# A change to a kernel

A Trainium2 kernel in Tile. Each change is traced through the code before it is run; then its result is given, and at the end why.

## The inputs

From the reference program:

~~~python
D_MODEL = 1024
BATCH = 1
SEQ = 256
DEPTH = 1
CHUNK = 64
CONV_K = 4
GDN_HEADS = D_MODEL // 128
GDN_DK = 128
GDN_DV = 128
GDN_QK = GDN_HEADS * GDN_DK
GDN_V = GDN_HEADS * GDN_DV
GDN_CONV_CH = 2 * GDN_QK + GDN_V
SSD_P = 64
SSD_HEADS = D_MODEL // SSD_P
SSD_G = 2
SSD_N = 128
SSD_INNER = SSD_HEADS * SSD_P
SSD_BC = SSD_G * SSD_N
SSD_CONV_CH = SSD_INNER + 2 * SSD_BC
MIX_WIDTH = GDN_V + SSD_INNER
IN_WIDTH = GDN_CONV_CH + GDN_V + 2 * GDN_HEADS + SSD_INNER + SSD_CONV_CH + SSD_HEADS
N_EXPERTS = 32
TOP_K = 4
D_FF = D_MODEL
SWIGLU_ALPHA = 1.702
SWIGLU_LIMIT = 7.0
EXPERT_BLOCK = 128
EPS = 1e-6
kernel_name = "hybrid_gdn_ssd_moe_adaln_block"
_first_inputs = setup_inputs
_narrow_inputs = setup_inputs
~~~

The reference program's inputs, by name, type and shape:

~~~text
x: float32 [1, 256, 1024]
c: float32 [1, 1024]
ada_w: float32 [1, 1024, 6144]
ada_b: float32 [1, 6144]
norm1_g: float32 [1, 1024]
norm2_g: float32 [1, 1024]
w_in: float32 [1, 1024, 6688]
gdn_conv_w: float32 [1, 4, 3072]
gdn_a_log: float32 [1, 8]
gdn_dt_bias: float32 [1, 8]
gdn_norm_g: float32 [1, 128]
ssd_conv_w: float32 [1, 4, 1536]
ssd_conv_b: float32 [1, 1536]
ssd_a_log: float32 [1, 16]
ssd_dt_bias: float32 [1, 16]
ssd_d: float32 [1, 16]
ssd_norm_g: float32 [1, 1024]
w_out: float32 [1, 2048, 1024]
router_w: float32 [1, 1024, 32]
router_b: float32 [1, 32]
moe_w_gu: float32 [1, 32, 1024, 2048]
moe_b_gu: float32 [1, 32, 2048]
moe_w_down: float32 [1, 32, 1024, 1024]
moe_b_down: float32 [1, 32, 1024]
final_g: float32 [1024]
~~~

## The kernel

This version passes the check below. Parts that the changes do not touch are left out, as marked.

~~~python
from contextlib import ExitStack, nullcontext
import concourse.bass as bass
import concourse.tile as tile
from concourse import mybir
from concourse._compat import with_exitstack
import concourse._compat as _compat
def _warn_once_fixed(msg, *args, **kwargs):
    pass
_compat.warn_once_per_call_stack = _warn_once_fixed
_compat.log.warn_once_per_call_stack = _warn_once_fixed
try:
    import concourse.bass as _b
    _b.log.warn_once_per_call_stack = _warn_once_fixed
except Exception:
    pass
FT = mybir.dt.float32
I32 = mybir.dt.int32
BF = mybir.dt.bfloat16
FR = mybir.dt.float32r
AF = mybir.ActivationFunctionType
OP = mybir.AluOpType
PSUM = bass.MemoryType.PSUM
AX = mybir.AxisListType
D = 1024
KT = D // 128
SEQ = 256
NH = 8
NS = 16
NE = 32
EPS = 1e-6
CAP = 64
XCAP = 32
XMAX = (SEQ - CAP) // XCAP
RING = 8
SLOTS = ("w5", "w6", "w7", "w0", "w1", "g", "odd", "c", "hT", "s2", "s1", "even", "xd", "s3", "w2", "w3", "w4", "yh",
         "yl", "xT")
@with_exitstack
def trunk_kernel(ctx: ExitStack, tc: tile.TileContext, x, c, ada_w, ada_b, norm1_g, norm2_g, w_in,
# ... lines 39 to 42 left out
    V, S, T, G = nc.vector, nc.scalar, nc.tensor, nc.gpsimd
    dbg = dbg or {}
    def dump(name, ap):
        if name in dbg:
            nc.gpsimd.dma_start(dbg[name], ap)
    const = ctx.enter_context(tc.tile_pool(name="const", bufs=1))
    ring = ctx.enter_context(tc.tile_pool(name="ring", bufs=1, reuse_waits="tile"))
    front = ExitStack()
    gd = front.enter_context(tc.tile_pool(name="gdn", bufs=1))
    fr = front.enter_context(tc.tile_pool(name="front", bufs=1))
    fc = front.enter_context(tc.tile_pool(name="frontc", bufs=1))
    ps = front.enter_context(tc.tile_pool(name="psum", bufs=1, space=PSUM))
    ps2 = front.enter_context(tc.tile_pool(name="psum2", bufs=1, space=PSUM))
    def slot(tag, name, dt=FT, size=2048):
        return ring.tile([128, size], dt, name=name, tag=tag, bufs=1)
    last_load = [None]
    def load(src, shape, tag, chain=False, steps=1):
        w = slot(tag, "w")
        n = 1
# ... lines 62 to 74 left out
    W = {}
    def fetch(n):
        while len(W) < min(n, len(seq)):
            e, i = seq[len(W)]
            src = gu_src[:, e, i] if i < 8 else dn_src[:, e, 2 * i - 16:2 * i - 14]
            W[e, i] = load(src, [2 * D] if i < 8 else [2, D], SLOTS[len(W) % len(SLOTS)], True,
                           2 if len(W) == len(seq) - 1 else 1)
    def pmm():
        return ps2.tile([128, 512], FT, name="mm", tag="mm", bufs=2)
    def pg():
        return ps.tile([128, 512], FT, name="g", tag="g", bufs=4)
    def piv():
        return ps2.tile([128, 2, 512], FT, name="iv", tag="iv", bufs=1)
    def ts(t):
        return slice(t * 128, t * 128 + 128)
    crows = fc.tile([8, 128], FT)
    nc.sync.dma_start(crows, c.rearrange("o (a p) -> (o a) p", p=128))
    ROW = {}
    def load_rows(tile_, col0, queue, what):
        r = 0
        for name, ap, n in what:
            queue.dma_start(tile_[r:r + n], ap.rearrange("o (a p) -> (o a) p", p=128))
            ROW[name] = col0 + r
            r += n
    rows = fc.tile([56, 128], FT)
    load_rows(rows, 0, nc.sync, (("n1", norm1_g, 8), ("ab", ada_b, 48)))
    xt = const.tile([128, 2, D], FT)
# ... lines 102 to 107 left out
    def part(tag, off, shape):
        if tag not in parts:
            parts[tag] = slot(tag, "t_" + tag)
        n = 1
        for d in shape:
            n *= d
        v = parts[tag][:, off:off + n]
        names = "abcd"[:len(shape)]
        return v if len(shape) == 1 else v.rearrange("p (" + " ".join(names) + ") -> p " + " ".join(names),
                                                     **{k: d for k, d in zip(names[1:], shape[1:])})
    BC = part("s3", 0, [4, SEQ])
    nth = {}
    def turn(name, n=2):
        nth[name] = (nth.get(name, -1) + 1) % n
        return nth[name]
    taken = [0]
    def tmp(n, dt=FT):
        taken[0] += n
        v = scratch[:, taken[0] - n:taken[0]]
        return v if dt is FT else v.bitcast(dt)
# ... lines 128 to 133 left out
    rows2 = fc.tile([48, 128], FT)
    load_rows(rows2, 64, nc.gpsimd, (("n2", norm2_g, 8), ("scb", ssd_conv_b, 12), ("sng", ssd_norm_g, 8),
                                     ("gng", gdn_norm_g, 1)))
    wbd = fc.tile([128, KT, 32], FT)
    nc.gpsimd.dma_start(wbd[:, :, 0:16], w_in[:, :, 4096:4112].rearrange("o (k p) n -> p (o k) n", p=128))
    nc.gpsimd.dma_start(wbd[:, :, 16:32], w_in[:, :, 6672:6688].rearrange("o (k p) n -> p (o k) n", p=128))
    prow = fc.tile([1, 96], FT)
    r0 = 0
    PR = {}
# ... lines 143 to 151 left out
    rw = fc.tile([128, KT, NE], FT)
    nc.gpsimd.dma_start(rw, router_w.rearrange("o (k p) e -> p (o k) e", p=128))
    g1b = fc.tile([128, D], FT)
    g2p = {cap: const.tile([128, D * cap // 128], FT, name=f"g2p{cap}") for cap in (CAP, XCAP)}
    ident = const.tile([128, 128], FT)
    V.tensor_scalar(ident, ji, 0.0, None, op0=OP.is_equal)
    incl = fc.tile([128, 128], FT)
    V.tensor_scalar(incl, ji, 0.0, None, op0=OP.is_ge)
    after_r = fc.tile([128, 128], FR, name="after")
    V.tensor_scalar(after_r, ji, 0.0, None, op0=OP.is_lt)
    after = after_r.bitcast(FT)
    before = fc.tile([128, 128], FT)
    V.tensor_scalar(before, ji, 0.0, None, op0=OP.is_gt)
    ones_r = fc.tile([128, 128], FR, name="ones")
    V.tensor_scalar(ones_r, ji, 0.0, 1.0, op0=OP.mult, op1=OP.add)
    ones = ones_r.bitcast(FT)
    half_r = fc.tile([128, 2, 128], FR, name="half")
# ... lines 169 to 173 left out
    colc = fc.tile([128, 4], FT)
# ... lines 175 to 178 left out
    quarter = fc.tile([128, 128], FT)
# ... lines 180 to 183 left out
    V.tensor_scalar(s64, pcol_i, 63, None, op0=OP.bitwise_and)
    x64 = tmp(64, I32)
    V.tensor_tensor(x64, l64, s64, op=OP.bitwise_xor)
    l64f = const.tile([128, 64], FT)
# ... lines 188 to 192 left out
    incl64 = fc.tile([128, 64], FT)
    V.tensor_tensor(incl64, l64f, s64f, op=OP.is_ge)
    id64 = fc.tile([128, 64], FT)
    V.tensor_tensor(id64, l64f, s64f, op=OP.is_equal)
    lt64 = tmp(64)
    V.tensor_tensor(lt64, l64f, s64f, op=OP.is_lt)
    after_br = fc.tile([128, 128], FR, name="afterb")
    V.tensor_scalar(after_br, ones, 0.0, None, op0=OP.mult)
# ... lines 201 to 205 left out
    for b in (1, 2, 4, 8, 16, 32):
        V.tensor_scalar(lvl, x64f, float(b), None, op0=OP.is_ge)
        m = fc.tile([128, 64], FT, name=f"mls{b}")
        V.scalar_tensor_tensor(m, x64f, float(2 * b), lvl, op0=OP.is_lt, op1=OP.mult)
        mls[b] = m
        if b == 1:
            m1sl = fc.tile([128, 64], FT)
            V.tensor_tensor(m1sl, m, incl64, op=OP.mult)
        V.tensor_tensor(m, m, lt64, op=OP.mult)
    def rsqrt(v, shape, pool, name):
        y = pool.tile(shape, FT, name=name + "y")
        t = pool.tile(shape, FT, name=name + "t")
        yi = y.bitcast(I32)
        V.tensor_scalar(yi, v.bitcast(I32), 1, None, op0=OP.logical_shift_right)
        V.tensor_scalar(yi, yi, -1.0, float(0x5F3759DF), op0=OP.mult, op1=OP.add)
        for it in range(3):
            V.tensor_tensor(t, y, y, op=OP.mult)
            V.scalar_tensor_tensor(t, t, -0.5, v, op0=OP.mult, op1=OP.mult)
            V.scalar_tensor_tensor(y, t, 1.5, y, op0=OP.add, op1=OP.mult)
        return y
    cact = fc.tile([128, KT], FT)
    cth = fc.tile([128, KT], FT)
# ... lines 228 to 231 left out
    V.tensor_scalar(cact, cact, 0.5, None, op0=OP.mult)
    cols = fc.tile([128, 128], FT)
    def to_cols(r, n, c0):
        p = pg()
        T.transpose(p[:, :n], r[:n], ident[:n, :n])
        V.tensor_copy(cols[:, c0:c0 + n], p[:, :n])
    to_cols(rows, 56, 0)
    def col(name, n):
        return cols[:, ROW[name]:ROW[name] + n]
    A1 = fc.tile([128, KT], FT)
    sh1 = fc.tile([128, KT], FT)
    A2 = const.tile([128, KT], FT)
    sh2 = const.tile([128, KT], FT)
    def run_all(gen):
        for _ in gen:
            pass
    units, issued, done, oacc, free = [], [0], [0], [], set()
    class Job:
        def __init__(self, unit, i):
            self.unit, self.i = unit, i
        def mm(self, part):
            self.unit.mm(self, part)
            if part and self.i:
                self.unit.release()
        def post(self):
            self.unit.post(self)
    class Win:
        def __init__(self, c0, *use):
            self.c0, self.use = c0, use
            self.jobs = [Job(self, i) for i in range(2)]
        def load(self):
            self.w = load(win_src[:, :, self.c0:self.c0 + 256], [KT, 256], self.tag, self in loads[:10])
        def release(self):
            self.w = None
            issue(self.tag)
        def mm(self, job, part):
            if part == 0:
                job.p = pmm()[:, :SEQ]
            self.mm_k(job, range(part * KT // 2, (part + 1) * KT // 2))
        def mm_k(self, job, ks):
            for k in ks:
                T.matmul(job.p, self.w[:, k, ts(job.i)], hT[:, k], start=(k == 0), stop=(k == KT - 1))
        def post(self, job):
            self.use[job.i](job.p)
    class Ada:
        def __init__(self, c0, finish):
            self.c0, self.finish = c0, finish
            self.jobs = []
        def load(self):
            self.w = load(ada_src[:, :, self.c0:self.c0 + 256], [KT, 256], self.tag, self in loads[:10])
# ... lines 282 to 305 left out
    def ada_cols(u, dst):
        p = pg()
        for i in range(2):
            last = T.matmul(p[:, i:i + 1], u.a[:, ts(i)], u.over[:, 0:1], start=True, stop=True)
        V.tensor_tensor(dst, p[:, 0:2], col("ab", 48)[:, u.c0 // 128:u.c0 // 128 + 2], op=OP.add)
        return last
    def ada_rows(u, dst):
        p = pg()
        for i in range(2):
            T.matmul(p[:, :256], ones_r, u.parts[:, i], start=(i == 0), stop=(i == 1))
        for d, r in dst:
            V.tensor_tensor(d, d, p[r, :256], op=OP.add)
    class Wout:
        def __init__(self, nn, kp):
            self.nn, self.kp = nn, kp
            self.jobs = [Job(self, i) for i in range(2)]
        def load(self):
            self.w = load(wout_src[:, 4 * self.kp:4 * self.kp + 4, self.nn * 512:self.nn * 512 + 512], [4, 512], self.tag, True)
        def release(self):
            self.w = None
            issue(self.tag)
        def mm(self, job, t):
            k0 = 4 * self.kp + 2 * job.i
            if k0 == 0 and t == 0:
                if self.nn:
                    oacc.append([pmm(), pmm()])
                else:
                    p2 = piv()
                    oacc.append([p2[:, 0], p2[:, 1]])
            for i in range(2):
                k = k0 + i
                T.matmul(oacc[self.nn][t], ys[self.kp][:, k % 4, ts(t)], self.w[:, 2 * job.i + i], start=(k == 0),
                         stop=(k == 15))
        def post(self, job):
            if self.kp == 3 and job.i == 1:
                residual(self.nn)
    class Early:
        def __init__(self, tag):
            self.tag = tag
        def load(self):
            fetch(len(W) + 1)
    def issue(tag):
        free.add(tag)
        while issued[0] < len(loads) and loads[issued[0]].tag in free:
            u = loads[issued[0]]
            free.remove(u.tag)
            issued[0] += 1
            u.load()
    def fill():
        todo, sums, late = None, [], []
        jobs = [j for u in units[KT + 2:] if not isinstance(u, Early) for j in (u.jobs or [u])]
        n = 4
        def between():
            if sums:
                try:
                    next(sums[0][0])
                except StopIteration:
                    late.append([1, sums.pop(0)[1]])
# ... lines 364 to 385 left out
        todo()
    def finish_ada(kind, c0, dst):
        u = Ada(c0, None)
        u.rows = kind is ada_rows
        u.finish = lambda: kind(u, dst)
        return u
# ... lines 392 to 397 left out
    for j in range(4):
        dst = []
        for cap in (CAP, XCAP):
# ... lines 401 to 403 left out
        pieces.append(finish_ada(ada_rows, 5 * D + 256 * j, dst))
    def conv(p, wc, bias, dst):
        acc = part("c", 1024 + turn("cacc") * SEQ, [SEQ])
        S.activation(acc, p, AF.Identity, bias=(0.0 if bias is None else bias), scale=wc(3))
        for s in (1, 2, 3):
            V.scalar_tensor_tensor(acc[:, s:], p[:, :SEQ - s], wc(3 - s), acc[:, s:], op0=OP.mult, op1=OP.add)
        th = part("c", 512 + turn("cth") * SEQ, [SEQ])
        S.activation(th, acc, AF.Tanh)
        if len(dst.shape) == 3:
            th, acc = (v.rearrange("p (c l) -> p c l", l=64) for v in (th, acc))
        V.scalar_tensor_tensor(dst, th, 1.0, acc, op0=OP.add, op1=OP.mult)
    def gate2(p, dst):
        th = part("c", 512 + turn("cth") * SEQ, [SEQ])
        S.activation(th, p, AF.Tanh, scale=0.5)
        if len(dst.shape) == 3:
            th, p = (v.rearrange("p (c l) -> p c l", l=64) for v in (th, p))
        V.scalar_tensor_tensor(dst, th, 1.0, p, op0=OP.add, op1=OP.mult)
    held = {}
    def hold(key, make):
        if key not in held:
            held[key] = make()
        return held[key]
    def pair_tile(pr, name):
        return part(("even", "odd")[pr % 2], ("kT", "qT", "vT", "zp").index(name) * 512, [4, 2, 64])
    def gdn_win(pr, kind):
        base = {"kT": 1024, "qT": 0, "vT": 2048, "zp": 3072}[kind]
        def use(hp):
            ct = (base + 256 * pr) // 128 + hp
            def f(p):
                dst = pair_tile(pr, kind)[:, :, hp]
                if kind == "zp":
                    gate2(p, dst)
                else:
                    conv(p, lambda j: cwg[:, j * 24 + ct:j * 24 + ct + 1], None, dst)
            return f
        return Win(base + 256 * pr, use(0), use(1))
    def ssd_win(c0, dst):
        def use(i):
            ct = (c0 - 5136) // 128 + i
            return lambda p: conv(p, lambda j: cws[:, j * 12 + ct:j * 12 + ct + 1], cbs[:, ct:ct + 1], dst(i))
        return Win(c0, use(0), use(1))
    def gate_tile(qd):
        return part("even", (3, 2, 0, 1)[qd] * 512, [2, SEQ])
    def ssd_gate(qd):
        def use(i):
            return lambda p: gate2(p, gate_tile(qd)[:, i])
        return Win(4112 + 256 * qd, use(0), use(1))
    def xT_(i):
        return hold("xT", lambda: slot("xT", "xT").rearrange("p (i m) -> p i m", i=8))[:, i]
# ... lines 453 to 475 left out
    ss1 = fc.tile([128, 2], FT)
# ... lines 477 to 510 left out
    cwg = fc.tile([128, 96], FT)
# ... lines 512 to 514 left out
    cws = fc.tile([128, 48], FT)
# ... lines 516 to 518 left out
    cbs = fc.tile([128, 12], FT)
    V.tensor_scalar(cbs, col("scb", 12), 0.5, None, op0=OP.mult)
    gng = fc.tile([128, 1], FT)
    V.tensor_scalar(gng, col("gng", 1), 0.5, None, op0=OP.mult)
    sng = fc.tile([128, 8], FT)
    V.tensor_scalar(sng, col("sng", 8), 0.5, None, op0=OP.mult)
    pb = fc.tile([128, 96], FT)
# ... lines 526 to 528 left out
    def halves(dst, src):
        sv = src.rearrange("p (i h) -> p i h", h=2)
        V.tensor_copy(dst[0:64], sv[0:64, :, 0])
        V.tensor_copy(dst[64:128], sv[64:128, :, 1])
    alh = fc.tile([128, 4], FT)
    halves(alh, pb[:, PR["al"]])
    dbh = fc.tile([128, 4], FT)
    halves(dbh, pb[:, PR["db"]])
    dcol = fc.tile([128, 8], FT)
    halves(dcol, pb[:, PR["sd"]])
    nal = fc.tile([128, 4], FT)
    S.activation(nal, alh, AF.Exp)
    V.tensor_scalar(nal, nal, -1.0, None, op0=OP.mult)
    nals = fc.tile([128, 16], FT)
# ... lines 543 to 548 left out
    bd = fr.tile([32, 4, 2, 64], FT, name="bd", tag="rot", bufs=3)
# ... lines 550 to 554 left out
    sp = fc.tile([128, 48], FT)
    beta = fc.tile([128, 4, 4], FT)
# ... lines 557 to 566 left out
    S.activation(beta, beta, AF.Exp, scale=-1.0)
    V.tensor_scalar(beta, beta, 1.0, None, op0=OP.add)
    V.reciprocal(beta, beta)
    ab_ = fc.tile([128, 48], FT)
    V.scalar_tensor_tensor(ab_, sp, -1.0, sp, op0=OP.mult, op1=OP.max)
    ee = fc.tile([128, 48], FT)
    S.activation(ee, ab_, AF.Exp, scale=-1.0)
    s1 = fc.tile([128, 48], FT)
    V.tensor_scalar(s1, ee, 2.0, None, op0=OP.add)
    V.reciprocal(s1, s1)
    V.tensor_tensor(s1, s1, ee, op=OP.mult)
    s2 = fc.tile([128, 48], FT)
    V.tensor_tensor(s2, s1, s1, op=OP.mult)
    pl = fc.tile([128, 48], FT)
# ... lines 581 to 583 left out
    V.scalar_tensor_tensor(pl, pl, 2.0, s1, op0=OP.add, op1=OP.mult)
    V.scalar_tensor_tensor(sp, sp, 0.0, pl, op0=OP.max, op1=OP.add)
    gg = fc.tile([128, 4, 4], FT)
# ... lines 587 to 589 left out
    sa = fc.tile([128, 2, 16], FT)
    V.tensor_tensor(sa, dtt, nals[:, None, :].to_broadcast([128, 2, 16]), op=OP.mult)
    gg2 = fc.tile([128, 2, 4, 4], FR)
    sa2 = fc.tile([128, 2, 2, 16], FR)
    for v2, v in ((gg2, gg), (sa2, sa)):
        V.tensor_copy(v2[:, 0], v)
        ins = V.tensor_tensor(v2[:, 1], v, v2[:, 0], op=OP.subtract)
# ... lines 597 to 600 left out
    kd = fc.tile([128, 4, 4], FT)
    cd = fc.tile([128, 2, 4, 4], FT)
    dec0 = fc.tile([128, 16], FT)
# ... lines 604 to 619 left out
    def bc64(m):
        return m[:, None, :].to_broadcast([128, 4, 64])
    def c4(v):
        return v.rearrange("p (c l) -> p c l", c=4)
    def gdn_pair(pr):
# ... lines 625 to 631 left out
        S.activation(qsq, qT, AF.Square, scale=128 * EPS ** 0.5)
# ... lines 633 to 639 left out
        DT = part("g", 512, [4, 64])
        S.activation(DT, c4(pd[:, :256]), AF.Exp)
        V.tensor_tensor(DT, DT, bc64(incl64), op=OP.mult)
        kk = gd.tile([128, 4], FT, name="kk", bufs=2)
        V.tensor_scalar(kk, pd[:, 256:260], EPS, None, op0=OP.add)
        rk = rsqrt(kk, [128, 4], gd, "rk")
        rinv = gd.tile([128, 4], FT, name="rinv", bufs=2)
        V.tensor_tensor(rinv, kk, rk, op=OP.mult)
        aa = gd.tile([128, 4], FT, name="aa", bufs=2)
        V.tensor_tensor(aa, rk, rk, op=OP.mult)
# ... lines 650 to 652 left out
        def scores(p, r):
            for ch in range(4):
                for hp in range(2):
                    T.matmul(p[hp * 64:hp * 64 + 64, ch * 64:ch * 64 + 64], kT[:, ch, hp], r[:, ch, hp],
                             start=True, stop=True)
# ... lines 658 to 660 left out
        N = part("s3", 1024, [4, 64])
        V.tensor_tensor(N, c4(p[:, 0:256]), aD, op=OP.mult)
        N1 = part("g", 1024, [4, 64])
        V.tensor_tensor(N1, N, bc64(m1sl), op=OP.mult)
        Q = Qb[pr % 2]
        eg = fr.tile([128, 4, 2, 64], FT, name="eg", tag="rot", bufs=3)
# ... lines 667 to 697 left out
        extra = side()
        def each(f):
            for i in range(2):
                for bank, hp in ((0, 0), (1, 1), (0, 1), (1, 0)):
                    f(bank, 2 * bank + i, slice(hp * 64, hp * 64 + 64), i)
        XZ = part("s2", 0, [2, 2, 2, 64])
# ... lines 704 to 711 left out
        for b in (2, 4, 8, 16, 32):
            Y = part("g", 1024, [4, 64])
# ... lines 714 to 739 left out
        for ch in range(4):
            if ch:
# ... lines 742 to 744 left out
                R = part("g", 1664 + ch % 2 * 128, [128])
                V.tensor_tensor(R, Vr[:, ch], p[:, :128], op=OP.subtract)
                yield
            else:
                R = Vr[:, 0]
            p = pg()
            T.matmul(p[:, :128], Zb[:, ch], R, start=True, stop=True)
            vt = part("s1", 1536 + ch % 2 * 128, [128])
            S.activation(vt, p[:, :128], AF.Copy, scale=aa[:, ch:ch + 1])
            yield
            if ch < 3:
# ... lines 756 to 760 left out
                if ch:
                    for hp in range(2):
                        V.scalar_tensor_tensor(S2[:, hp], St[:, hp], cd[:, hp, ch, pr:pr + 1],
                                               pS[:, hp, :128], op0=OP.mult, op1=OP.add)
                else:
                    V.tensor_copy(S2, pS[:, :, :128])
            T.matmul(pO[:, ts(ch)], vt, Q[:, ch], start=True, stop=(ch == 0))
            if ch:
                for hp in range(2):
                    T.matmul(pO[:, ch * 128 + hp * 64:ch * 128 + hp * 64 + 64], St[:, hp], qT[:, ch, hp],
                             start=False, stop=(hp == 1))
            yield
            if ch < 3:
                St = S2
        osq = fr.tile([128, 4, 128], FT, name="osq", tag="rot", bufs=3)
# ... lines 776 to 781 left out
        vv = gd.tile([128, 4], FT, name="vv", bufs=2)
# ... lines 783 to 795 left out
    def run(gen, upto, steps):
        left = 2 * (upto - done[0])
        owed = 0.0
        for _ in gen:
            owed += left / steps
            while owed >= 1:
                next(filler, None)
                owed -= 1
        while done[0] < upto:
            next(filler)
        next(filler, None)
    bias3 = const.tile([96, 3 * D], BF)
    bf = tmp(D)[:96]
    chores = []
    def gate_chore(dst, c0):
        chores.append(lambda: nc.sync.dma_start(dst, ada_b[:, c0:c0 + dst.shape[1]].to_broadcast(list(dst.shape))))
    def bias_load(i, src):
        chores.append(lambda: nc.sync.dma_start(bf[32 * i:32 * i + 32], src))
    def bias_part(j):
        def f():
            bp = fr.tile([96, D], BF, name=f"bias{j}", tag="rot", bufs=3)
            V.tensor_copy(bp, bf)
            if j < 2:
                V.tensor_tensor(bf, bf, bp, op=OP.subtract)
            for i in range(3):
                nc.scalar.dma_start(bias3[32 * j:32 * j + 32, i * D:i * D + D], bp[32 * i:32 * i + 32])
        chores.append(f)
# ... lines 823 to 825 left out
    n = 0
    for cap, g in g2p.items():
        for i in range(128 // cap):
            gate_chore(g[i * cap:i * cap + cap], 5 * D + i * D * cap // 128)
            if n < 3:
                bias_part(n)
# ... lines 832 to 839 left out
    def ssd():
# ... lines 841 to 845 left out
        CB = part("s1", 0, [4, 128])
# ... lines 847 to 864 left out
        for g in range(2):
            hs_ = slice(8 * g, 8 * g + 8)
            xe = fr.tile([128, 8, 64], FT, name="xe", tag="rot", bufs=3)
            V.tensor_tensor(xe, xd[:, 0, hs_], dec0[:, hs_][:, :, None].to_broadcast([128, 8, 64]), op=OP.mult)
            p = pg()
            T.matmul(p, Bt[:, g], xe.rearrange("p h d -> p (h d)"), start=True, stop=True)
            S.activation(hst[g], p, AF.Copy)
            yield
        pn = pg()
        def make_ra(qd, t):
            r = [fr.tile([128, 512], FR, name="ra", tag="rot", bufs=3) for i in range(2)]
            for i, E in enumerate((V, G)):
                E.tensor_tensor(c4(r[i]), incl[:, None, :].to_broadcast([128, 4, 128]),
                                sa2[:, i, t, 4 * qd:4 * qd + 4][:, :, None].to_broadcast([128, 4, 128]), op=OP.mult)
            return r
        ras = make_ra(0, 0)
        yield
        for qd in range(4):
# ... lines 883 to 924 left out
            if qd % 2:
# ... lines 926 to 930 left out
                s4 = gd.tile([128, 2], FT, name="s4")
# ... lines 932 to 947 left out
    fetch(len(W) + 5)
    V.scalar_tensor_tensor(A2, A2, 1.0, col("n2", 8), op0=OP.add, op1=OP.mult)
    rwA = fc.tile([128, KT, NE], FT)
    V.tensor_tensor(rwA, rw, A2[:, :, None].to_broadcast([128, KT, NE]), op=OP.mult)
    p = pg()
    for k in range(KT):
        T.matmul(p[:NE, 0:1], rw[:, k], sh2[:, k:k + 1], start=(k == 0), stop=(k == KT - 1))
    ccol = fc.tile([NE, 1], FT)
    V.tensor_copy(ccol, p[:NE, 0:1])
    crow = fc.tile([128, NE], FT)
    def router_row():
        p = pg()
        T.transpose(p[:, :NE], ccol.to_broadcast([NE, 128]), ident[:NE, :NE])
        V.tensor_tensor(crow, p[:, :NE], pb[:, PR["rb"]], op=OP.add)
    dump("g1b", g1b)
    dump("A2", A2)
    id3 = const.tile([96, NE], BF)
    for j in range(3):
        V.tensor_copy(id3[32 * j:32 * j + 32], ident[0:NE, 0:NE])
    slots = {}
    for cap in (CAP, XCAP):
        slots[cap] = const.tile([128, 128], FT, name=f"slots{cap}")
        for i in range(128 // cap):
            V.tensor_scalar(slots[cap][:, i * cap:i * cap + cap], l64f[:, :cap], 1.0, None, op0=OP.add)
    odd = const.tile([128, 2], FT, name="odd")
    for i in range(4):
        V.memset(odd[32 * i:32 * i + 32, i % 2:i % 2 + 1], 1.0)
        V.memset(odd[32 * i:32 * i + 32, 1 - i % 2:2 - i % 2], 0.0)
    ss2 = fc.tile([128, 2, 4], FT)
    late = {}
    def residual(n):
        ns = slice(n * 512, (n + 1) * 512)
        if not late:
            late["x1T"] = slot("xT", "x1T").rearrange("p (k m) -> p k m", k=KT)
            late["plg"] = pg()
        x1T, plg = late["x1T"], late["plg"]
        for t in range(2):
            o = fr.tile([128, 512], FT, name="otmp", tag="rot", bufs=3)
            for c in (slice(0, 256), slice(256, 512)):
                nc_ = slice(n * 512 + c.start, n * 512 + c.stop)
                V.tensor_tensor(o[:, c], oacc[n][t][:, c], g1b[:, nc_], op=OP.mult)
                V.tensor_tensor(xt[:, t, nc_], xt[:, t, nc_], o[:, c], op=OP.add)
                i = 2 * n + c.start // 256
                S.activation(o[:, c], xt[:, t, nc_], AF.Square, accum_out=ss2[:, t, i:i + 1])
            p = pg()
            for i in range(4):
                T.transpose(p[:, ts(i)], xt[:, t, n * 512 + i * 128:n * 512 + (i + 1) * 128], ident)
            S.activation(x1T[:, 4 * n:4 * n + 4, ts(t)], c4(p), AF.Copy)
            for k in range(4 * n, 4 * n + 4):
                late["last"] = T.matmul(plg[:, n * 64 + t * 32:n * 64 + t * 32 + 32], x1T[:, k, ts(t)], rwA[:, k],
                                        start=(k == 4 * n), stop=(k == 4 * n + 3))
    run(ssd(), 62, 26)
    fetch(len(W) + 4)
    for _ in filler:
        pass
    plg = late["plg"]
    dump("x1", xt)
    s2s = fc.tile([128, 2], FT)
    V.tensor_reduce(s2s, ss2, op=OP.add, axis=AX.X)
    V.tensor_scalar(s2s, s2s, 1.0 / D, EPS, op0=OP.mult, op1=OP.add)
    rs2 = rsqrt(s2s, [128, 2], const, "n2s")
    def rt(name, n=NE, pool=fc):
        return pool.tile([128, 2, n], FT, name=name)
# ... lines 1011 to 1015 left out
    m8 = fc.tile([128, 2, 8], FT)
    for t in range(2):
        V.max(m8[:, t], lg[:, t])
    thr = m8[:, :, 3:4].to_broadcast([128, 2, NE])
    gt = rt("gt", pool=const)
    V.tensor_tensor(gt, lg, m8[:, :, 0:1].to_broadcast([128, 2, NE]), op=OP.subtract)
    S.activation(gt, gt, AF.Exp)
    sel = rt("sel")
    V.tensor_tensor(sel, lg, thr, op=OP.is_gt)
    ngt = fc.tile([128, 2], FT)
    V.tensor_reduce(ngt, sel, op=OP.add, axis=AX.X)
    eqs = rt("eqs")
    V.tensor_tensor(eqs, lg, thr, op=OP.is_equal)
    eq = rt("eq")
    V.tensor_copy(eq, eqs)
    V.tensor_tensor(eq[:, :, 0:1], eq[:, :, 0:1], ngt[:, :, None], op=OP.add)
    cum = rt("cum")
    for t in range(2):
        V.tensor_tensor_scan(cum[:, t], ones[:, :NE], eq[:, t], 0.0, op0=OP.mult, op1=OP.add)
    V.scalar_tensor_tensor(eqs, cum, 4.0, eqs, op0=OP.is_le, op1=OP.mult)
    V.tensor_tensor(sel, sel, eqs, op=OP.add)
    p = pg()
    for t in range(2):
        T.matmul(p[0:32, 64:96], ones[:, 0:32], sel[:, t], start=(t == 0), stop=(t == 1))
    T.matmul(p[:, 0:32], before, sel[:, 0], start=True, stop=True)
    T.matmul(p[:, 32:64], before, sel[:, 1], start=True, stop=False)
    posm = T.matmul(p[:, 32:64], ones, sel[:, 0], start=False, stop=True)
    nmax = fc.tile([1, 1], FT)
    V.tensor_reduce(nmax, p[0:1, 64:96], op=OP.max, axis=AX.X)
    nblk = fc.tile([1, NE + 1], I32)
    V.tensor_scalar(nblk[:, :NE], p[0:1, 64:96], float(CAP), float(XCAP - 1 - CAP), op0=OP.max, op1=OP.add)
    V.tensor_scalar(nblk[:, NE:], nmax, float(CAP), float(XCAP - 1 - CAP), op0=OP.max, op1=OP.add)
    xblk = const.tile([1, NE + 2], I32)
    V.tensor_scalar(xblk[:, :NE + 1], nblk, XCAP.bit_length() - 1, None, op0=OP.arith_shift_right)
    V.tensor_scalar(xblk[:, NE + 1:], xblk[:, NE:NE + 1], 1.0, None, op0=OP.subtract)
    V.tensor_tensor(xblk[:, NE + 1:], xblk[:, NE + 1:], xblk[:, NE - 1:NE], op=OP.max)
    pos = rt("pos", pool=const)
    V.scalar_tensor_tensor(pos, p[:, :64].rearrange("p (t e) -> p t e", t=2), 1.0, sel, op0=OP.add, op1=OP.mult)
    V.tensor_tensor(gt, gt, sel, op=OP.mult)
    den = fc.tile([128, 2], FT)
    V.tensor_reduce(den, gt, op=OP.add, axis=AX.X)
    V.reciprocal(den, den)
    V.tensor_tensor(gt, gt, den[:, :, None].to_broadcast([128, 2, NE]), op=OP.mult)
    dump("lg", lg)
    dump("gt", gt)
    dump("pos", pos)
    front.close()
    mk = ctx.enter_context(tc.tile_pool(name="moe", bufs=2, reuse_waits="tile"))
    pm = ctx.enter_context(tc.tile_pool(name="pmoe", bufs=1, space=PSUM, reuse_waits="tile"))
    pa = ctx.enter_context(tc.tile_pool(name="pacc", bufs=1, space=PSUM, reuse_waits="tile"))
    pacc = [pa.tile([128, 2, 512], FT, name=f"acc{t}") for t in range(2)]
    def pw(tag="pw"):
        return pm.tile([128, 512], FT, name=tag, tag=tag)
    class Block:
        def __init__(self, weights, pick, cap=CAP):
            self.w, self.id, self.cap = weights, pick, cap
            self.parts = 128 // cap
            self.wid = D // self.parts
            self.nt = self.wid // 128
        def rows(self, j):
            return slice(j * self.cap, (j + 1) * self.cap)
        def cols(self, j):
            return slice(j * self.wid, (j + 1) * self.wid)
        def pick(self, pcol, gcol):
            self.P = mk.tile([128, 2, CAP], FT, name="P")[:, :, :self.cap]
            self.PG = mk.tile([128, 2, 128], FT, name="PG")
            sl = slots[self.cap]
            for t in range(2):
                V.tensor_scalar(self.P[:, t], sl[:, :self.cap], pcol(t), rs2[:, t:t + 1], op0=OP.is_equal, op1=OP.mult)
            for t in range(2):
                V.tensor_scalar(self.PG[:, t], sl, pcol(t), gcol(t), op0=OP.is_equal, op1=OP.mult)
        def gather(self):
            p = pw()
            for t in range(2):
                for h in range(self.parts):
                    T.matmul(p[self.rows(h), :self.wid], self.P[:, t], xt[:, t, self.cols(h)],
                             start=(t == 0), stop=(t == 1))
            self.xg = mk.tile([128, 512], FT, name="xg", tag="ye", bufs=1)[:, :self.wid]
            S.activation(self.xg, p[:, :self.wid], AF.Copy)
        def features(self):
            p = pw()
            nt, cap = self.nt, self.cap
            for i in range(nt):
                T.transpose(p[:, ts(i)], self.xg[:, ts(i)], ident)
            self.xe = xe = mk.tile([128, KT, cap], FT, name=f"xe{cap}", bufs=1)
            for k in range(KT):
                c0 = k % nt * 128 + k // nt * cap
                V.tensor_scalar(xe[:, k], p[:, c0:c0 + cap], A2[:, k:k + 1], sh2[:, k:k + 1], op0=OP.mult, op1=OP.add)
            p = pw("pU")
            for t in range(2):
                T.transpose(p[:, ts(t)], self.PG[:, t], ident)
            pt = p[:, :256].rearrange("p (t m) -> p t m", t=2)
            if self.parts == 2:
                QT = mk.tile([128, 2, 128], FR, name="QT", bufs=3)
                V.tensor_scalar(QT, pt, 0.0, None, op0=OP.is_gt)
                self.QT = [QT, QT]
            else:
                self.QT = [mk.tile([128, 2, 128], FR, name=f"QT{i}", bufs=1) for i in range(2)]
                for i in range(2):
                    V.tensor_scalar(self.QT[i], pt, 0.0, odd[:, i:i + 1], op0=OP.is_gt, op1=OP.mult)
            self.gs = mk.tile([128, 1], FT, name=f"gs{cap}", bufs=2 if cap == CAP else 1)
            V.tensor_reduce(self.gs, p[:, :256], op=OP.add, axis=AX.X)
        def gate_up(self):
            wid = self.wid
            self.pG = pw("pG")[:, :wid]
            self.pU = pw("pU")[:, :wid]
            idcol = self.id.to_broadcast([96, self.cap])
            def hid(v, o, j):
                return v[:, o:o + D].rearrange("p (q a r) -> p a q r", a=self.parts, r=self.nt)[:, j]
            quads = [(pp[self.rows(j)].rearrange("p (q r) -> p q r", r=self.nt), o, j)
                     for pp, o in ((self.pG, 0), (self.pU, D)) for j in range(self.parts)]
            for dst, o, j in quads:
                T.matmul(dst, idcol, hid(bias3, o, j), start=True, stop=False)
            for k in range(KT):
                for dst, o, j in quads:
                    self.last = T.matmul(dst, self.xe[:, k], hid(self.w(k), o, j), start=False, stop=(k == KT - 1))
        def swiglu(self):
            self.ga = ga = mk.tile([128, 512], FT, name="ga", bufs=1)[:, :self.wid]
            V.tensor_scalar(ga, self.pG, 7.0, None, op0=OP.min)
            th = mk.tile([128, 512], FT, name="th", bufs=1)[:, :self.wid]
            S.activation(th, ga, AF.Tanh, scale=0.851)
            up = mk.tile([128, 512], FT, name="up", bufs=1)[:, :self.wid]
            V.tensor_scalar(up, self.pU, 7.0, -7.0, op0=OP.min, op1=OP.max)
            V.scalar_tensor_tensor(ga, th, 1.0, ga, op0=OP.add, op1=OP.mult)
            V.scalar_tensor_tensor(ga, up, 1.0, ga, op0=OP.add, op1=OP.mult)
        def hidden(self):
            p = pw("pG")
            for i in range(self.nt):
                T.transpose(p[:, ts(i)], self.ga.rearrange("p (q r) -> p r q", r=self.nt)[:, i], ident)
            self.hT = mk.tile([128, 4, 128], FT, name="hTe", bufs=1)[:, :self.nt]
            S.activation(self.hT, p[:, :self.wid].rearrange("p (i m) -> p i m", i=self.nt), AF.Copy, scale=0.5)
        def down(self):
            wid = self.wid
            self.pY = pY = pw("pY" if self.cap == CAP else "pw")[:, :wid]
            idcol = self.id.to_broadcast([96, self.cap])
            for n in range(self.parts):
                T.matmul(pY[self.rows(n)], idcol, bias3[:, 2 * D + n * wid:2 * D + (n + 1) * wid],
                         start=True, stop=False)
            for k in range(KT):
                for n in range(self.parts):
                    T.matmul(pY[self.rows(n)], self.hT[:, k % self.nt, self.rows(k // self.nt)],
                             self.w(8 + k // 2)[:, k % 2, self.cols(n)], start=False, stop=(k == KT - 1))
        def result(self, steps=1):
            wid = self.wid
            ye = mk.tile([128, 512], FT, name="ye", tag="ye", bufs=1)[:, :wid]
            self.yh = mk.tile([128, 512], FR, name="yh", bufs=1)[:, :wid]
            self.yl = mk.tile([128, 512], FR, name="yl", bufs=1)[:, :wid]
            for i in range(steps):
                c = slice(i * wid // steps, (i + 1) * wid // steps)
                V.scalar_tensor_tensor(ye[:, c], self.pY[:, c], self.gs, g2p[self.cap][:, c], op0=OP.mult, op1=OP.mult)
                S.activation(self.yh[:, c], ye[:, c], AF.Copy)
                V.tensor_tensor(self.yl[:, c], ye[:, c], self.yh[:, c], op=OP.subtract)
        def scatter(self, steps=1):
            w = self.wid // steps
            for t in range(2):
                for i in range(steps):
                    for n in range(self.parts):
                        c = n * self.wid
                        half_ = slice(c // 512 * 64, c // 512 * 64 + 64)
                        dst = pacc[t][:, c // 512, c % 512 + i * w:c % 512 + (i + 1) * w]
                        for part in (self.yh, self.yl):
                            T.matmul(dst, self.QT[n % 2][half_, t], part[half_, i * w:(i + 1) * w], start=False,
                                     stop=part is self.yl, skip_group_check=True)
    GROUP = 4
    def extra_blocks(e):
        n = min(e + GROUP, NE)
        return nc.values_load_multi_w_load_instructions(xblk[0:1, e:n + 2 * (n == NE)], min_val=0, max_val=XMAX)
    fetch(len(SLOTS))
    for (n, t), after in zip(((0, 0), (0, 1), (1, 0), (1, 1)), (late["last"], late["last"], posm, posm)):
        with tc.issue_after(after.ins):
            T.matmul(pacc[t][:, n], ident, xt[:, t, n * 512:n * 512 + 512], start=True, stop=True)
    def block(e):
        return Block(lambda i: W[e, i], id3[:, e:e + 1])
    def extra_block(weights, pick, pcol, gcol):
        blk = Block(weights, pick, XCAP)
        blk.pick(pcol, gcol)
        blk.gather()
        blk.features()
        blk.gate_up()
        blk.swiglu()
        blk.hidden()
        blk.down()
        blk.result()
        blk.scatter()
    def extra(e):
        pc = mk.tile([128, 2, 1], FT, name="pc")
        V.tensor_scalar(pc, pos[:, :, e:e + 1], float(CAP), None, op0=OP.subtract)
        extra_block(lambda i: W[e, i], id3[:, e:e + 1], lambda t: pc[:, t], lambda t: gt[:, t, e:e + 1])
    def rest():
        tags = [t for t in SLOTS if t not in {SLOTS[n % len(SLOTS)] for n in range(len(seq) - 12, len(seq))}]
        with tc.For_i(0, NE) as e:
            nx = nc.values_load(xblk[0:1, bass.ds(e, 1)], min_val=0, max_val=XMAX)
            pc = mk.tile([128, 2, 1], FT, name="pc")
            V.tensor_copy(pc, pos[:, :, bass.ds(e, 1)])
            V.tensor_scalar(pc, pc, float(CAP), None, op0=OP.subtract)
            gc = mk.tile([128, 2, 1], FT, name="gc", bufs=1)
            V.tensor_copy(gc, gt[:, :, bass.ds(e, 1)])
            ic = mk.tile([96, 1], BF, name="ic", bufs=1)
            V.tensor_copy(ic, id3[:, bass.ds(e, 1)])
            with tc.For_i(1, nx):
                V.tensor_scalar(pc, pc, float(XCAP), None, op0=OP.subtract)
                ws = {}
                def weights(i):
                    if i not in ws:
                        if i < 8:
                            ws[i] = load(gu_src[:, bass.ds(e, 1), i].rearrange("p o n -> p (o n)"), [2 * D], tags[i])
                        else:
                            ws[i] = load(dn_src[:, bass.ds(e, 1), 2 * i - 16:2 * i - 14]
                                         .rearrange("p o k n -> p (o k) n"), [2, D], tags[i - 8])
                    return ws[i]
                extra_block(weights, ic, lambda t: pc[:, t], lambda t: gc[:, t])
    with tc.issue_after(late["last"].ins):
        tc.mark_branch_hint_location("more0", engines=[nc.tensor.engine])
    cur = block(0)
    cur.pick(lambda t: pos[:, t, 0:1], lambda t: gt[:, t, 0:1])
    cur.gather()
    cur.features()
    prev = None
    for e in range(n_static):
        fetch(12 * e + len(SLOTS))
        nxt = block(e + 1) if e + 1 < n_static else None
        if nxt:
            nxt.pick(lambda t: pos[:, t, e + 1:e + 2], lambda t: gt[:, t, e + 1:e + 2])
        if e % GROUP == 0:
            nxs = extra_blocks(e)[1]
        with tc.If(nxs[e % GROUP if nxt else -1] > 0, label=f"more{e}", preferred_fallthrough_block=True):
            if nxt:
                extra(e)
            else:
                with tc.If(nxs[e % GROUP] > 0):
                    extra(e)
                with tc.If(nxs[-2] > 1):
                    rest()
        if not nxt:
            fgb = slot(SLOTS[4], "fgb")[:, :D]
            nc.sync.dma_start(fgb, final_g.rearrange("(o d) -> o d", o=1).to_broadcast([128, D]))
        if prev:
            prev.result()
        cur.gate_up()
        cur.swiglu()
        if nxt:
            with tc.issue_after(cur.last.ins):
                tc.mark_branch_hint_location(f"more{e + 1}", engines=[nc.tensor.engine])
        if prev:
            with tc.issue_after(cur.last.ins):
                prev.scatter()
        if nxt:
            with tc.issue_after(cur.last.ins):
                nxt.gather()
        cur.hidden()
        if nxt:
            nxt.features()
        cur.down()
        prev = cur
        cur = nxt
    if prev:
        prev.result(2)
# ... lines 1273 to 1277 left out
    for t in range(2):
        ss = mk.tile([128, 1], FT, name=f"fss{t}", bufs=1)
        S.activation(junk, acc[t], AF.Square, accum_out=ss)
        V.tensor_scalar(ss, ss, 1.0 / D, EPS, op0=OP.mult, op1=OP.add)
        rf.append(rsqrt(ss, [128, 1], mk, f"rf{t}"))
    for t in range(2):
        o = slot(SLOTS[6 + t], "o")[:, :D]
# ... lines 1285 to 1288 left out
_INS = ['x', 'c', 'ada_w', 'ada_b', 'norm1_g', 'norm2_g', 'w_in', 'gdn_conv_w', 'gdn_a_log', 'gdn_dt_bias',
        'gdn_norm_g', 'ssd_conv_w', 'ssd_conv_b', 'ssd_a_log', 'ssd_dt_bias', 'ssd_d', 'ssd_norm_g', 'w_out',
        'router_w', 'router_b', 'moe_w_gu', 'moe_b_gu', 'moe_w_down', 'moe_b_down', 'final_g']
_OUTS = [((1, 256, 1024), 'float32')]
def kernel(**inputs):
    import numpy as _np
    import concourse.bacc as _bacc
    from concourse.bass_utils import run_bass_kernel_spmd as _run
    nc = _bacc.Bacc("TRN2", target_bir_lowering=False, num_devices=1)
    arrays, args = {}, []
    for name in _INS:
        a = _np.ascontiguousarray(inputs[name])
        arrays[f"in_{name}_dram"] = a
        args.append(nc.dram_tensor(f"in_{name}_dram", a.shape, mybir.dt.from_np(a.dtype), kind="ExternalInput").ap())
    for i, (shape, dtype) in enumerate(_OUTS):
        dt = mybir.dt.from_np(_np.dtype(dtype))
        args.append(nc.dram_tensor(f"out_{i}_dram", shape, dt, kind="ExternalOutput").ap())
    with tile.TileContext(nc) as tc:
        trunk_kernel(tc, *args)
    r = _run(nc, [arrays], core_ids=[0])
    return r.results[0]["out_0_dram"]
~~~

## The check

Each version is built for the chip and then run in the instruction-level simulator with its race detector on. The run must end, and the outputs must be finite and agree with the reference within bounds. A version can fail by a data race, a semaphore race, a deadlock, NaN or inf, wrong values, a read of memory that it has not written, or a refusal by the build. The simulator fills memory that was never written with NaN and refuses most reads of bytes that still belong to an earlier tile. Tile gives a tile its slot at its first write; tiles of one tag take their slots in the order in which the code first writes them, while other ready work may be reordered; a deadlock over slots is found when the kernel is built. The race detector takes semaphore waits and drains, with what follows from them, as order. Queue order serves between TensorE's matmuls and transposes, except in the row-tile case below; on another engine it does not order a compute instruction's write after an earlier compute instruction's read, whatever the distance. It also counts as data races, when nothing orders them, two engines on one PSUM bank and 32-partition quadrant, reads included; two matmuls from different row tiles of one tiling mode into one bank and quadrant; and two Pool instructions in which different Q7 cores both read or both write the same 16 partitions, the cores being counted from each operand's start partition. A wait on an engine's compute instruction covers its earlier compute instructions. Most reads of SBUF or PSUM bytes last written under another tensor's name are refused, padding included.

## Change 1, to the kernel above

~~~diff
--- before.py
+++ after.py
@@ -1035,22 +1035,16 @@
     V.scalar_tensor_tensor(eqs, cum, 4.0, eqs, op0=OP.is_le, op1=OP.mult)
     V.tensor_tensor(sel, sel, eqs, op=OP.add)
     p = pg()
-    for t in range(2):
-        T.matmul(p[0:32, 64:96], ones[:, 0:32], sel[:, t], start=(t == 0), stop=(t == 1))
     T.matmul(p[:, 0:32], before, sel[:, 0], start=True, stop=True)
     T.matmul(p[:, 32:64], before, sel[:, 1], start=True, stop=False)
     posm = T.matmul(p[:, 32:64], ones, sel[:, 0], start=False, stop=True)
-    nmax = fc.tile([1, 1], FT)
-    V.tensor_reduce(nmax, p[0:1, 64:96], op=OP.max, axis=AX.X)
-    nblk = fc.tile([1, NE + 1], I32)
-    V.tensor_scalar(nblk[:, :NE], p[0:1, 64:96], float(CAP), float(XCAP - 1 - CAP), op0=OP.max, op1=OP.add)
-    V.tensor_scalar(nblk[:, NE:], nmax, float(CAP), float(XCAP - 1 - CAP), op0=OP.max, op1=OP.add)
-    xblk = const.tile([1, NE + 2], I32)
-    V.tensor_scalar(xblk[:, :NE + 1], nblk, XCAP.bit_length() - 1, None, op0=OP.arith_shift_right)
-    V.tensor_scalar(xblk[:, NE + 1:], xblk[:, NE:NE + 1], 1.0, None, op0=OP.subtract)
-    V.tensor_tensor(xblk[:, NE + 1:], xblk[:, NE + 1:], xblk[:, NE - 1:NE], op=OP.max)
+    with tc.issue_after(posm.ins):
+        for t in range(2):
+            T.matmul(p[0:32, 64:96], ones[:, 0:32], sel[:, t], start=(t == 0), stop=(t == 1))
     pos = rt("pos", pool=const)
     V.scalar_tensor_tensor(pos, p[:, :64].rearrange("p (t e) -> p t e", t=2), 1.0, sel, op0=OP.add, op1=OP.mult)
+    count = const.tile([1, NE], FT)
+    V.tensor_copy(count, p[0:1, 64:96])
     V.tensor_tensor(gt, gt, sel, op=OP.mult)
     den = fc.tile([128, 2], FT)
     V.tensor_reduce(den, gt, op=OP.add, axis=AX.X)
@@ -1083,13 +1077,13 @@
             for t in range(2):
                 V.tensor_scalar(self.P[:, t], sl[:, :self.cap], pcol(t), rs2[:, t:t + 1], op0=OP.is_equal, op1=OP.mult)
             for t in range(2):
-                V.tensor_scalar(self.PG[:, t], sl, pcol(t), gcol(t), op0=OP.is_equal, op1=OP.mult)
+                self.picked = V.tensor_scalar(self.PG[:, t], sl, pcol(t), gcol(t), op0=OP.is_equal, op1=OP.mult)
         def gather(self):
             p = pw()
             for t in range(2):
                 for h in range(self.parts):
-                    T.matmul(p[self.rows(h), :self.wid], self.P[:, t], xt[:, t, self.cols(h)],
-                             start=(t == 0), stop=(t == 1))
+                    self.gathered = T.matmul(p[self.rows(h), :self.wid], self.P[:, t], xt[:, t, self.cols(h)],
+                                             start=(t == 0), stop=(t == 1))
             self.xg = mk.tile([128, 512], FT, name="xg", tag="ye", bufs=1)[:, :self.wid]
             S.activation(self.xg, p[:, :self.wid], AF.Copy)
         def features(self):
@@ -1181,9 +1175,11 @@
         n = min(e + GROUP, NE)
         return nc.values_load_multi_w_load_instructions(xblk[0:1, e:n + 2 * (n == NE)], min_val=0, max_val=XMAX)
     fetch(len(SLOTS))
-    for (n, t), after in zip(((0, 0), (0, 1), (1, 0), (1, 1)), (late["last"], late["last"], posm, posm)):
+    def residual_start(n, t, after):
         with tc.issue_after(after.ins):
             T.matmul(pacc[t][:, n], ident, xt[:, t, n * 512:n * 512 + 512], start=True, stop=True)
+    for n, t, behind in ((0, 0, late["last"]), (0, 1, late["last"]), (1, 0, posm)):
+        residual_start(n, t, behind)
     def block(e):
         return Block(lambda i: W[e, i], id3[:, e:e + 1])
     def extra_block(weights, pick, pcol, gcol):
@@ -1229,6 +1225,20 @@
     cur = block(0)
     cur.pick(lambda t: pos[:, t, 0:1], lambda t: gt[:, t, 0:1])
     cur.gather()
+    residual_start(1, 1, cur.gathered)
+    nmax = mk.tile([1, 1], FT, name="nmax", bufs=1)
+    nblk = mk.tile([1, NE + 1], I32, name="nblk", bufs=1)
+    xblk = const.tile([1, NE + 2], I32)
+    with tc.issue_after(cur.picked.ins):
+        V.tensor_reduce(nmax, count, op=OP.max, axis=AX.X)
+        V.tensor_scalar(nblk[:, :NE], count, float(CAP), float(XCAP - 1 - CAP), op0=OP.max, op1=OP.add)
+        V.tensor_scalar(nblk[:, NE:], nmax, float(CAP), float(XCAP - 1 - CAP), op0=OP.max, op1=OP.add)
+        V.tensor_scalar(xblk[:, :NE + 1], nblk, XCAP.bit_length() - 1, None, op0=OP.arith_shift_right)
+        V.tensor_scalar(xblk[:, NE + 1:], xblk[:, NE:NE + 1], 1.0, None, op0=OP.subtract)
+        V.tensor_tensor(xblk[:, NE + 1:], xblk[:, NE + 1:], xblk[:, NE - 1:NE], op=OP.max)
+    nxs = extra_blocks(0)[1]
+    with tc.If(nxs[0] > 0, label="more0", preferred_fallthrough_block=True):
+        extra(0)
     cur.features()
     prev = None
     for e in range(n_static):
@@ -1236,16 +1246,17 @@
         nxt = block(e + 1) if e + 1 < n_static else None
         if nxt:
             nxt.pick(lambda t: pos[:, t, e + 1:e + 2], lambda t: gt[:, t, e + 1:e + 2])
-        if e % GROUP == 0:
+        if e and e % GROUP == 0:
             nxs = extra_blocks(e)[1]
-        with tc.If(nxs[e % GROUP if nxt else -1] > 0, label=f"more{e}", preferred_fallthrough_block=True):
-            if nxt:
-                extra(e)
-            else:
-                with tc.If(nxs[e % GROUP] > 0):
+        if e:
+            with tc.If(nxs[e % GROUP if nxt else -1] > 0, label=f"more{e}", preferred_fallthrough_block=True):
+                if nxt:
                     extra(e)
-                with tc.If(nxs[-2] > 1):
-                    rest()
+                else:
+                    with tc.If(nxs[e % GROUP] > 0):
+                        extra(e)
+                    with tc.If(nxs[-2] > 1):
+                        rest()
         if not nxt:
             fgb = slot(SLOTS[4], "fgb")[:, :D]
             nc.sync.dma_start(fgb, final_g.rearrange("(o d) -> o d", o=1).to_broadcast([128, D]))
~~~

### Trace

Step 1. The diff, in order.
- Routing: the count matmuls into `p[0:32, 64:96]` move behind `posm`. The `nmax`/`nblk`/`xblk` chain leaves this place. A new `count` tile, const, [1, 32] FT, is copied from `p[0:1, 64:96]`.
- `pick` and `gather`: handles `self.picked` and `self.gathered` are kept.
- `residual_start`: banks (0,0), (0,1) and (1,0) start as before; (1,1) moves after `cur.gather()`, behind `cur.gathered`.
- Before the loop: `nmax`, `nblk` (mk, bufs=1), `xblk` (const), the V chain, `extra_blocks(0)`, then the If "more0" with `extra(0)`. All of it stands between `cur.gather()` and `cur.features()`.
- Loop: `extra_blocks` and the If are skipped at e = 0.

Step 2. Does the moved count group harm the position columns? `p` is one bank. Issue order is now group 0:32, group 32:64 (closed by `posm`), then `start=True` on columns 64:96, partitions 0:32. The Trainium skill's PSUM page says `first_mm` clears has_written bits over the bank and quadrant, not data. Both position groups have issued their last matmul by then, and matmuls complete in program order, so no later add finds a cleared bit. The count group's second matmul adds on columns whose bits the first one set. Closed by `issue_after(posm.ins)`.

Step 3. Bank conflict: `pos` is made by V reading `p[:, :64]` while the count matmuls may still be due in the same bank, quadrant 0. Both accesses are to one tile, and Tile tracks overlap by bank and puts a wait between two engines on it. The read in `V.tensor_copy(count, p[0:1, 64:96])` follows its matmuls by the same tracking. Closed.

Step 4. Is `count` a legal source? [1, 32] fp32, one PSUM input, SBUF output. `nmax` reduces [1, 32] to [1, 1]. `nblk[:, :NE]` takes 32 columns and `nblk[:, NE:]` one. The values are those of the old chain: max(count, 64) − 33, then shifted by 5. Count 64 gives 31, hence 0; count 65 gives 32, hence 1. The last cell, `xblk[:, NE + 1:]`, is written by the subtract from column 32 and then by the max with column 31. All 34 cells are written before the load of `xblk[0:1, 0:4]`. The space added is a few small tiles. Closed.

Step 5. pacc[1][:, 1]: is it written before `extra(0)` scatters into it with `start=False`? `residual_start(1, 1, cur.gathered)` is traced before the If, and the scatter comes after it on the same bank and engine. `cur.gathered` is bound by the last trip of `gather` (t = 1, h = 1, since parts = 2 at cap 64). The three other banks are started earlier. Closed.

Step 6. Are the weights for `extra(0)` loaded? It reads `W[0, i]`, i from 0 to 11. `fetch(len(SLOTS))` ran before and makes the first 20 pieces present, which cover expert 0's 12, given the (e, i) order that `fetch(12 * e + len(SLOTS))` implies; the line building `seq` is left out. `pos`, `gt`, `id3`, `rs2` and `odd` are all set beforehand. Closed.

Step 7. Slots across the new If, starting with bufs=2 tags of mk. `P`: cur has one, the extra block the second. `PG`: cur's stays live, since `cur.features()` transposes it later; the extra block takes the second. `pc` has two. `xe32`, `QT0`, `QT1` and `gs32` are tags apart from cur's `xe64`, `QT` and `gs64`. These fit.

Step 8. Tag "ye", bufs=1. Its users are
`self.xg = mk.tile([128, 512], FT, name="xg", tag="ye", bufs=1)[:, :self.wid]` in `gather`, and
`ye = mk.tile([128, 512], FT, name="ye", tag="ye", bufs=1)[:, :wid]` in `result`.
First-write order after the change:
 a. cur.xg, written by the `S.activation` in `cur.gather()`;
 b. the extra block's xg, in `blk.gather()`;
 c. the extra block's ye, in `blk.result()`.
Before the change, `cur.features()` stood between a and b. The readers of cur.xg are the four transposes `T.transpose(p[:, ts(i)], self.xg[:, ts(i)], ident)` in `cur.features()`, now traced after the whole If. The one slot of "ye" is given back only when every accessor of cur.xg has run. So write b waits for those four transposes.

Step 9. Question: may the scheduler bring `cur.features()` ahead of the If, as ready work? Its first transpose writes `p = pw()`, tag "pw", one buffer in `pm`. First writes on "pw" in code order: cur.gather, extra gather, extra features, extra down (`"pY" if self.cap == CAP else "pw"` gives "pw" at cap 32), then cur.features. Tiles of a tag are first written in that order, so cur.features' pw tile comes after the extra block's features tile. That tile is written by transposes that read the extra block's xg, which is write b. The circle is:
 - write b waits for the release of cur.xg;
 - that release waits for cur.features' transposes;
 - those wait for the extra block's later pw tiles;
 - these wait for write b.
Reordering cannot open it. Apart from this, instructions outside an If are not interleaved with those inside, so the transposes could not slip in between b and its successors either.

Step 10. Does a false condition at run time rescue it? No: slots are assigned while building, and the body of the If is scheduled whether or not `nxs[0] > 0` would hold for the data. `reuse_waits="tile"` adds no second slot to a tag with bufs=1.

Step 11. Compare the later trips, to check that the count is not too strict. At e = 1 the order is `nxt.gather()` and `nxt.features()` inside trip 0, then `extra(1)` in trip 1; xg of block 1 is already consumed. `prev.result()` comes after the If, so its ye is not yet open. At the last trip `rest()` finds "ye" free in the same way. Only the hoisted `extra(0)` meets a live xg.

Step 12. Remaining places. The hint for "more0" is still traced before its If, and labels more1 onward are unchanged. `nxs` from `extra_blocks(0)` serves e = 1 to 3, and e = 4 reloads. The `issue_after(cur.picked.ins)` edges point backwards on V only. None makes a fault.

Step 13. Weighing: arithmetic, PSUM flags and initial writes hold. The one fault is the single "ye" slot, held by cur.xg across a block that must take it twice before cur.xg's reader may run. It holds for every schedule and every input, and would be met while building, before any simulated run. The forecast is a deadlock over slots.

Verdict before the run: it deadlocks (chance of passing: 4 in 100).

### Result

The version deadlocked.

~~~text
DeadlockException: Deadlock detected!
Tile pY_4032 (needed by I-4033, InstMatmult from kernel.py::1146) is waiting for a slot of tag 'pY' (without tag= or offset=, a tile's tag is its name) of pool 'pmoe' (bufs=1); all of that tag's slots are held by pY_3700.
Tile xg_3422 (needed by I-3404, BassTileConditionalBlock from kernel.py::1240) is waiting for a slot of tag 'ye' of pool 'moe' (bufs=1); all of that tag's slots are held by xg_3351.
Tile w_3719 (needed by I-3720, InstDMACopy from kernel.py::70) is waiting for a slot of tag 'w5' of pool 'ring' (bufs=1); all of that tag's slots are held by w_2363.
If the tiles on a line above must be live at the same time, raise bufs= for their tag or give some of them another tag.
  line 1317, in kernel: with tile.TileContext(nc) as tc:
~~~

## Trying a fix

Steps 8 and 9 found it: the ye line has xg_3422, the extra block's write in the conditional at line 1240, waiting for xg_3351, block 0's. The waits of pY_4032 and w_3719 follow from it. Block 0's features must precede that conditional.

~~~diff
--- before.py
+++ after.py
@@ -1237,8 +1237,8 @@
         V.tensor_scalar(xblk[:, NE + 1:], xblk[:, NE:NE + 1], 1.0, None, op0=OP.subtract)
         V.tensor_tensor(xblk[:, NE + 1:], xblk[:, NE + 1:], xblk[:, NE - 1:NE], op=OP.max)
+    cur.features()
     nxs = extra_blocks(0)[1]
     with tc.If(nxs[0] > 0, label="more0", preferred_fallthrough_block=True):
         extra(0)
-    cur.features()
     prev = None
     for e in range(n_static):
~~~

The four transposes that read block 0's xg now precede the conditional, so the one ye slot is free when extra(0) takes it, and the pw order no longer closes a circle. P, PG, pc and QT need no further slots. The count chain, the deferred bank start and the early conditional stay. What remains is a fault that the build's stop hid, in the moved count matmuls or the small new tiles; steps 2 to 6 give no sign of one. Chance of passing: 88 in 100.

The patched version passed the check.

The run confirms that with `cur.features()` ahead of the If labelled "more0" the build finds an order and the simulated outputs agree; it was not run on a chip. The patch cures the fault for the check. It gives up starting `extra_blocks(0)` and that If ahead of block 0's features; the moved count matmuls, the `xblk` chain and the bank start stay. That the other two lines of the message followed is borne out: both went with this one move.

## Why change 1 failed

What decides the case is `bufs=1` on the tag "ye", together with the check's rule that tiles of one tag are first written in code order. Before the change `cur.features()` stood ahead of the loop and so ahead of every If; each later block's features likewise come in the trip before the next If. That order of gather, features, If kept the one slot free for an extra block.

On a chip. The build stops while the instructions are being ordered, so no program exists and nothing reaches a chip.

The trace in hindsight. The forecast was right, by the real cause, and steps 8 and 9 decided it. Recounted: `nt` is 512/128 = 4, SLOTS has 20 tags, a count of 64 gives 31 and so 0, a count of 65 gives 32 and so 1, and `xblk` has 34 cells.

The message names the whole conditional block as the one in need and does not print the "pw" link of step 9. Step 6 rested on the left-out `seq` line, and step 10's word on `reuse_waits="tile"` was an inference. The failing version never ran, so it tested nothing of the PSUM reasoning in steps 2, 3 and 5; the patched version keeps those lines and passed, which agrees with that reasoning.

To carry over. When a conditional block is moved between a tile's write and its last read, compare the live tiles of every tag that the block also takes with that tag's `bufs`; at `bufs=1` one live tile is enough to fill it. If the tiles still live hold all the slots that the block needs, and their last reader's own output tile shares a tag with tiles that the block first writes only after it has such a slot, no reordering frees it.
